# A change to a kernel

A Trainium2 kernel in Tile. Each change is traced through the code before it is run; then its result is given, and at the end why.

## The inputs

From the reference program:

~~~python
D_MODEL = 1024
BATCH = 1
SEQ = 512
DEPTH = 1
GRID_W = 64
CTX_LEN = 256
EPS = 1e-6
MLA_HEADS = 4
MLA_Q_LORA = 256
MLA_KV_LORA = 128
MLA_NOPE = 128
MLA_ROPE = 64
MLA_V = 128
MLA_WIDTH = MLA_HEADS * MLA_V
ROPE_BASE = 10000.0
ATTN_BLOCK = 128
HG_HEADS = 4
HG_K = 128
HG_V = 64
HG_WIDTH = HG_HEADS * HG_V
HG_CHUNK = 64
FN_GROUPS = 4
FN_GROUP_DIM = 64
FN_WIDTH = FN_GROUPS * FN_GROUP_DIM
MIX_WIDTH = MLA_WIDTH + HG_WIDTH + FN_WIDTH
FFN_HIDDEN = -(-8 * D_MODEL // (3 * 256)) * 256
O_CQ = 0
O_CKV = O_CQ + MLA_Q_LORA
O_KR = O_CKV + MLA_KV_LORA
O_HQ = O_KR + MLA_ROPE
O_HFF = O_HQ + HG_HEADS * HG_K
O_HFB = O_HFF + HG_HEADS * HG_K
O_HI = O_HFB + HG_HEADS * HG_K
O_HG = O_HI + HG_WIDTH
O_FN = O_HG + HG_WIDTH
IN_WIDTH = O_FN + FN_WIDTH
DEPTH_2 = 2
D_FF = 4 * D_MODEL
NORM_EPS = 1e-6
N_EVEN = (DEPTH_2 + 1) // 2
N_ODD = DEPTH_2 // 2
GDN_HEADS = 8
GDN_HEAD_DIM = 64
GDN_WIDTH = GDN_HEADS * GDN_HEAD_DIM
GDN_CONV = 4
GDN_CHUNK = 64
SC_CONV = 3
NSA_HEADS = 16
def setup_inputs(seed=0):
    out = dict(first_inputs(seed))
    for name, value in second_inputs(seed + 1).items():
        if name != "x":
            out[name + "_2"] = value
    return out
def setup_inputs(seed=0):
    import zlib
    import numpy as np
    out = dict(_drawn_inputs(seed))
    spreads = {}
    factors = {'norm1_g': 4.46,
     'q_norm_g': 8.0,
     'kv_norm_g': 8.0,
     'hg_norm_g': 7.572,
     'mix_norm_2': 38.477,
     'mlp_norm_2': 200.0,
     'final_norm_2': 190.141,
     'ev_o_norm_2': 200.0,
     'od_cmp_pos_2': 200.0,
     'norm2_g': 8.0,
     'od_cmp_k_w1_2': 23.272,
     'od_cmp_k_w2_2': 23.176,
     'od_w_in_2': 8.0,
     'od_cmp_v_w1_2': 8.0,
     'od_cmp_v_w2_2': 8.0,
     'od_w_out_2': 8.0}
    for name, (base, spread) in spreads.items():
        noise = np.random.default_rng([zlib.crc32(name.encode()), seed]).standard_normal(out[name].shape)
        drawn = base * np.exp(spread * noise) if base else spread * noise
        out[name] = jnp.asarray(drawn.astype(out[name].dtype))
    for name, factor in factors.items():
        out[name] = (out[name] * factor).astype(out[name].dtype)
    return out
~~~

## The kernel

This version passes the check below. Parts that the changes do not touch are left out, as marked.

~~~python
# ... lines 1 to 5 stand in the diff
from concourse import mybir
F32 = mybir.dt.float32
F32R = mybir.dt.float32r
U32 = mybir.dt.uint32
I32 = mybir.dt.int32
AF = mybir.ActivationFunctionType
OP = mybir.AluOpType
AX = mybir.AxisListType
PSUM = bass.MemoryType.PSUM
D = 1024
T = 512
# ... lines 17 to 42 left out
NCST = _cst_cols()
NCST2 = _cst2_cols()
TAB = ["mcos", "msin"]
class Body:
    def __init__(self, tc, I, O, dbg=None, stop=None):
        self.tc, self.nc, self.I, self.O = tc, tc.nc, I, O
        self.dbg = dbg or {}
        self.stop = stop
        self.side, self.ticks, self.done = [], 1, set()
    def pool(self, name, bufs, **k):
        return self.es.enter_context(self.tc.tile_pool(name=name, bufs=bufs, reuse_waits="tile", **k))
    def tags(self, **k):
        for n, bufs in k.items():
            self.pools[n] = self.pool(n, bufs)
    def psum(self, **k):
        for n, bufs in k.items():
            self.pools[n] = self.pool(n, bufs, space=PSUM)
    def t(self, tag, shape, dtype=F32, name=None):
        return self.pools[tag].tile(list(shape), dtype, name=name or tag, tag=tag)
    def sm(self, shape, dtype=F32, name="sm"):
        return self.psm_.tile(shape, dtype, name=name, tag="sm")
    def bank(self, shape=(128, 512), name="bk", tag="b"):
        return self.pools[tag].tile(list(shape), F32, name=name, tag=tag)
    def bank2(self, shape=(128, 1024), name="bb"):
        return self.pools["bb"].tile(list(shape), F32, name=name, tag="bb")
    def debug(self, name, ap, dst=None):
        if name in self.dbg:
            d = self.O[name] if dst is None else dst(self.O[name])
            self.nc.sync.dma_start(d, ap)
    def split(self, hi, lo, src):
        self.nc.scalar.copy(hi, src)
        self.nc.vector.tensor_tensor(lo, src, hi.bitcast(F32), OP.subtract)
    def wload(self, name, idx, kt, w, eng=None):
        nc = self.nc
        n = kt * w
        self.tick()
        raw = self.praw.tile([128, n], F32, name="raw", tag="raw")
        nc.sync.dma_start(raw, self.I[name][idx])
        hi = self.phi.tile([128, n], F32R, name="whi", tag="whi")
        lo = self.plo.tile([128, n], F32R, name="wlo", tag="wlo")
        nc.scalar.copy(hi, raw)
        (eng or nc.vector).tensor_tensor(lo, raw, hi.bitcast(F32), OP.subtract)
        return hi.rearrange("p (k w) -> p k w", k=kt), lo.rearrange("p (k w) -> p k w", k=kt)
    def tick(self):
        for _ in range(self.ticks):
            if self.side:
                self.side.pop(0)()
# ... lines 90 to 94 left out
    def fmg(self, out, W, c0, cn, h, cols=slice(None)):
        wh, wl = W
        kt = wh.shape[1]
        for k in range(kt):
            self.mm3(out, wh[:, k, c0:c0 + cn], wl[:, k, c0:c0 + cn], h[0](k)[:, cols], h[1](k)[:, cols],
                     k == 0, k == kt - 1)
            yield
    def fm(self, *a, **k):
# ... lines 103 to 109 stand in the diff
            try:
                d = next(e[1])
                e[0] = d if isinstance(d, str) else n + d
            except StopIteration:
                self.lights.remove(e)
        def force():
            light(next(e for e in self.lights if due(e, True)))
        with self.tc.manual_schedule(engines={mybir.EngineType.PE}):
            for need in heavy:
                n += 1
                for e in list(self.lights):
                    if due(e):
                        light(e)
                while need and need not in self.done:
# ... lines 124 to 135 stand in the diff
        nc = self.nc
        nc.vector.tensor_scalar(v, ss, 1.0 / n, 1e-6, op0=OP.mult, op1=OP.add)
        nc.vector.tensor_scalar(r.bitcast(I32), v.bitcast(I32), -0.5, float(0x5f3759df), op0=OP.mult, op1=OP.add)
        for _ in range(3):
            nc.vector.tensor_tensor(a, r, r, OP.mult)
# ... lines 141 to 143 left out
    def rsq_sm(self, ss, n, w):
        t = self.prs.tile([128, 3, 8], F32, name="rs", tag="rs")
        return self.rsq(ss, n, *[t[:, i, :w] for i in range(3)])
    def by_token(self, out, sq, n=1, sel=None):
        w = sq(0).shape[1] // 128
        sel = self.ones[:, 0:1] if sel is None else sel
# ... lines 150 to 154 left out
    def spread(self, out, r, D, lhs=None):
        w = r.shape[1]
        lhs = self.ones if lhs is None else lhs
        self.nc.vector.tensor_tensor(D.rearrange("p (t i) -> p t i", t=w), self.ident[:, None, :].to_broadcast([128, w, 128]),
                                     r[:, :, None].to_broadcast([128, w, 128]), OP.mult)
# ... lines 160 to 162 left out
    def vcol(self, n, i=None):
        v, (o, w) = (self.vec, VEC[n]) if n in VEC else (self.vec2, VEC2[n])
        return v[:, o:o + w] if i is None else v[:, o + i:o + i + 1]
    def phase(self):
        st = ExitStack()
        self.es = st
        return st
    def run(self):
        with ExitStack() as es:
            self.es = es
            self.pools = {}
            self.pc = self.pool("cst", 1)
# ... lines 175 to 177 left out
            self.psm_ = self.pool("sm", 12)
            self.prs = self.pool("rs", 2)
            self.tags(s=12, w=5)
            for ph in (self.block1, self.ffn1, self.gdn, self.mlp0, self.nsa, self.mlp1):
                if ph == self.ffn1:
                    self.pn = self.pool("pn", 1)
                    cst2 = self.pn.tile([128, NCST2], F32, name="cst2")
                    self.nc.sync.dma_start(cst2, self.I["cst2"])
                    self.vec2 = self.pn.tile([128, NV2], F32, name="vec2")
# ... lines 187 to 192 stand in the diff
                    return
    def block1(self):
        self.tags(hp0=3, hp1=3, hw0=4, hw1=4, st0=3, st1=3, fc=2, V=2, o=4)
        self.p1 = self.pool("p1", 1)
        outer = self.es
        with self.phase():
            self.psum(b=2, hb0=1, hb1=1, bb=2)
            self.block1_in(self.start())
        with self.phase():
            self.psum(b=2, bb=3)
# ... lines 203 to 205 left out
    def mod_piece(self, pm, g, k, half):
        nc = self.nc
        raw = self.praw.tile([128, 1024], F32, name="raw", tag="raw")
        c = g * 2048 + half * 1024
        nc.sync.dma_start(raw, self.I["w_mod"][k * 128:(k + 1) * 128, c:c + 1024])
        for j in range(2):
            q = 32 * (2 * half + j)
            nc.tensor.matmul(pm[q:q + 32, :], self.cs[:, k, :], raw[:, j * 512:(j + 1) * 512], start=k == 0, stop=k == 7)
    def mod_turn(self, pm, g):
        nc = self.nc
        sm = self.t("w", [128, 512], name="mods")
        nc.vector.tensor_copy(sm, pm)
        pt = self.bank((128, 4, 128), name="pmt")
# ... lines 219 to 225 left out
    def start(self):
        nc, I = self.nc, self.I
        self.vec = self.pc.tile([128, NV], F32, name="vec")
        nc.sync.dma_start(self.vec, I["vec"])
        xt, ct = [self.t("s", [128, 4, 512]) for _ in range(2)], self.t("s", [128, 8, 256])
# ... lines 231 to 234 left out
        self.cs = self.p1.tile([128, 8, 32], F32, name="cs")
# ... lines 236 to 240 left out
        self.ident = c("ident")
# ... lines 242 to 277 left out
        G = self.p1.tile([128, 8, 2], F32, name="G1")
# ... lines 279 to 297 left out
    def block1_in(self, modulate_ctx):
# ... lines 299 to 302 left out
        def gates(d, blk):
            F, FC = self.t("s", [128, 4, 4, 128], name="F"), self.t("fc", [128, 2, 4, 128])
            for m in range(4):
                W = self.wload("w_in", blk + m, 8, 128)
# ... lines 307 to 312 left out
        def project(blk, h, evac):
            W = self.wload("w_in", blk, 8, 128)
            z = self.bank(name="z")
            self.fm(z, W, 0, 128, h)
            evac(z)
# ... lines 318 to 322 left out
        def token_major(blk, n, evac):
            W = [self.wload("w_tm", blk + i, 4, 256) for i in range(2)]
            for t in range(n):
                z = self.bank(name="zt")[:, :256]
                for i in range(2):
                    self.tm(z, W[i], self.hx if t < 4 else self.hc, slice((t % 4) * 128, (t % 4) * 128 + 128),
                            k0=4 * i, last=i == 1)
                evac(t, z)
        def latent():
            t = self.t("s", [128, 2, 768], name="ckv")
            self.ckv, self.kr = t[:, 0], t[:, 1]
            for m, dst in ((0, self.ckv), (1, self.kr)):
                W = self.wload("w_in", 12 + m, 8, 128)
# ... lines 336 to 367 left out
    def hg_levels(self, d, KB, QA, F, n, score):
# ... lines 369 to 372 left out
        for l in range(7):
# ... lines 374 to 377 left out
            nb = n * 64 // m
# ... lines 379 to 394 left out
        pt = self.bank((128, 4, 128), name="kbt", tag=f"hb{d}")
        for h in range(4):
            nc.tensor.transpose(pt[:, h], KBc[:, h], self.ident)
        kt = self.t(f"hw{d}", [128, 4, 128], name="kt")
# ... lines 399 to 415 left out
        S = None
        for c in ((0, 1), (1, 0))[d]:
            S = self.hg_advance(d, KC[:, c], self.V(4 + c), Tt[:, c], S)
        F, Q = flat(F4), flat(self.Q)
# ... lines 420 to 487 left out
        cat = self.t("s", [128, 2, 2, 512], F32R, name="cat")
# ... lines 489 to 525 left out
        W = self.wload("w_fourier", 0, 2, 256)
        cat = self.t("s", [128, 2, 2, 512], F32R, name="cat")
# ... lines 528 to 539 left out
    def mla_prepare(self):
# ... lines 541 to 547 left out
        ss = self.bank2(name="ss")
# ... lines 549 to 562 left out
        KS = self.t("s", [128, 2, 768], F32R, name="KS")
        KS = [KS[:, 0], KS[:, 1]]
        self.split(KS[0], KS[1], self.kr)
        q = [lambda k: qn[:, 0, k], lambda k: qn[:, 1, k]]
        W = self.wload("w_uqr", 0, 2, 256)
        QS = self.t("s", [128, 4, 512], F32R, name="QS")
# ... lines 569 to 579 left out
        self.kvn, self.qn, self.KS, self.QS = kvn, q, KS, QS
    def mla(self):
        nc = self.nc
        kvn, q, KS, QS = self.kvn, self.qn, self.KS, self.QS
        W = self.wload("w_ukv", 0, 1, 1024)
# ... lines 585 to 592 left out
        def head(h):
            K = self.t("s", [128, 2, 768], F32R, name="KN")
# ... lines 595 to 601 left out
            QN = QNs[-1][:, h % 2]
# ... lines 603 to 607 left out
        for h in range(4):
            if h % 2 == 0:
                cat = self.t("s", [128, 2, 2, 512], F32R, name="cat")
                self.cat_at.append([cat[:, 0], cat[:, 1]])
            K, QN = nxt
# ... lines 613 to 615 left out
    def mla_head(self, h, K, KS, QN, QS, mV, ohi, olo):
        nc = self.nc
        scale = 1.0 / math.sqrt(192.0)
        for qt in range(4):
            t = slice(qt * 128, qt * 128 + 128)
            S = self.bank2(name="S")
# ... lines 622 to 628 left out
            P = self.t("hp0", [128, 768], name="P")
# ... lines 630 to 632 left out
            pt = S.rearrange("p (j t) -> p j t", j=8)
            for j in range(6):
                nc.tensor.transpose(pt[:, j], P[:, j * 128:(j + 1) * 128], self.ident)
            PT = self.t("hp1", [128, 6, 128], name="PTs")
# ... lines 637 to 641 left out
    def block1_out(self):
        nc = self.nc
        self.cat = [lambda k, i=i: (self.cat_at[k // 2][i] if k < 4 else (self.cat_hg, self.cat_fn)[k // 2 - 2][i])[:, k % 2]
                    for i in range(2)]
# ... lines 646 to 650 left out
        for m in range(8):
            W = self.wload("w_out", m, 8, 128)
# ... lines 653 to 657 left out
        ps = self.bank2(name="ss")[:, :512]
# ... lines 659 to 661 left out
        G = self.pc.tile([128, 8], F32, name="G2")
# ... lines 663 to 681 left out
    def mlp(self, groups, hidden, down, evac):
# ... lines 683 to 687 left out
        def go_down(c, hid):
            for q in range(4):
                W = self.wload(*down(c, q), 256)
# ... lines 691 to 702 left out
    def prenorm(self, k, acc):
# ... lines 704 to 706 left out
        nc.vector.scalar_tensor_tensor(self.h[1](k), x, g, self.h[0](k).bitcast(F32), op0=OP.mult, op1=OP.subtract)
        for a, s in acc:
            self.sumsq(a, x, k, 1.0 if s is None else s[:, k:k + 1])
    def nt(self, name):
        return self.pn.tile([128, 512], F32, name=name, tag=name)
    @property
    def rB(self):
        for _ in self.rB_steps():
            pass
        return self._rB
    def rB_steps(self):
        if callable(self._rB):
# ... lines 719 to 725 stand in the diff
            self.done.add("rB")
        self._rB = f
    def spread_sb(self, ps, r, name):
        self.spread(ps, r, self.nt("rv"))
        t = self.nt(name)
        self.nc.scalar.copy(t, ps)
        return t
    def ffn1(self):
        nc = self.nc
        self.psum(b=2, c=4, ss=2)
        acc = [self.nt("acc"), self.nt("rv")]
        g = self.pc.tile([128, 8], F32, name="G3")
        nc.vector.tensor_tensor(g, self.vcol("fng"), self.vcol("mixn")[:, :8], OP.mult)
        groups = [[20, 21]] + [list(range(i, i + 4)) for i in range(0, 20, 4)]
        def hidden(j, hi, lo):
            z = [self.bank(name="gu", tag="c") for _ in range(2)]
            if j == groups[0][0]:
                W = [self.wload("w_gu", 2 * j + i, 8, 128) for i in range(2)]
# ... lines 744 to 746 left out
            else:
                for i in range(2):
                    self.fm(z[i], self.wload("w_gu", 2 * j + i, 8, 128), 0, 128, self.h)
# ... lines 750 to 761 left out
        def f():
            ps = self.bank(name="ss", tag="g")
            s0, s1 = self.by_token(ps, lambda k: acc[0]), self.by_token(ps[:, 4:], lambda k: acc[1])
            r = self.rsq_sm(s0, D, 4)
            v = self.sm([128, 4])
            nc.vector.tensor_tensor(v, r, r, OP.mult)
            nc.vector.tensor_tensor(v, v, s1, OP.mult)
            rB = self.rsq_sm(v, D, 4)
            nc.vector.tensor_tensor(rB, rB, r, OP.mult)
            yield 8
            self._rB = self.spread_sb(ps, rB, "rB")
            self.done.add("rB")
            yield "f2"
            ps = self.bank(name="rs", tag="g")
            self.spread(ps, r, self.t("w", [128, 512], name="rv"))
            rx = self.nt("acc")
            nc.scalar.copy(rx, ps)
            for k in range(8):
                nc.vector.scalar_tensor_tensor(self.x(k), self.x(k), self.vcol("fng", k), rx, op0=OP.mult, op1=OP.mult)
        self._rB = f
    def gdn(self):
        nc = self.nc
        self.tags(cv=2, p=8, t2=5, l=5, S=1)
        self.psum(b=2, g=3, sc=2, lv=1)
        self.pv = self.pool("vv", 1)
        self.wq, self.half, self.ke, self.cb, self.cat = [], [], [], [], []
        def heavy():
            yield from self.front_first()
            for n in "z0 z1 f1 z2 f2 z3 f3 s0 s1 s2 s3".split():
                yield from {"f": self.front, "z": self.silu_z, "s": self.short_conv}[n[0]](int(n[1]))
            self.done.add("h")
            yield "r0"
            self.cats = [lambda k, i=i: (self.cb[i] if k < 4 else self.cat[i])[:, k % 4] for i in range(2)]
            yield from self.mix_part("ev_out", self.cats)
# ... lines 796 to 812 left out
    def mix_part(self, w, c):
        for m in range(8):
            z = self.bank(name="z")
            yield from self.fmg(z, self.wload(w, m, 6, 128), 0, 128, c)
            self.nc.vector.tensor_tensor(self.x(m), self.x(m), z, OP.add)
    def mix_out(self, w, c, layer, n=1):
        nc = self.nc
        acc = self.nt("acc")
        for m in range(8):
            if m % n == 0:
                W = self.wload(*w(m))
            z = self.bank(name="z")
            self.fm(z, W, m % n * 128, 128, c)
            nc.vector.tensor_tensor(self.x(m), self.x(m), z, OP.add)
            self.debug(f"x2m_{layer}", self.x(m), lambda o: o[:, m])
            if m == 0:
                self.gains(self.vcol("mlpn")[:, 8 * layer:8 * layer + 8])
            self.prenorm(m, [(acc, None)])
        self.norm_of(acc)
    def sv(self, n, name):
        return self.pv.tile([128, n], F32, name=name, tag=name)
    def narrow(self, name, w, out, tag="b"):
        nc = self.nc
        raw = self.praw.tile([128, 8, w], F32, name="raw", tag="raw")
        nc.sync.dma_start(raw, self.I[name][0].rearrange("p (k w) -> p k w", k=8))
        W = self.phi.tile([128, 8, 2, w], F32R, name="whi", tag="whi")
        self.split(W[:, :, 0], W[:, :, 1], raw)
        z = self.bank(name="zn", tag=tag)[:2 * w]
        for k in range(8):
            for i in range(2):
                nc.tensor.matmul(z, W[:, k].rearrange("p i w -> p (i w)"), self.h[i](k), start=k + i == 0, stop=k + i == 8)
            yield 1
        yield "rB"
        t = self.t("w", [128, 512], name="nw")[:2 * w]
        nc.vector.tensor_tensor(t, z, self.rB[:2 * w], OP.mult)
        yield 2
        pt = self.bank((128, 4, 128), name="nt", tag=tag)
        for k in range(4):
            nc.tensor.transpose(pt[:, k, :2 * w], t[:, k * 128:(k + 1) * 128], self.ident[:2 * w, :2 * w])
        c = out.shape[2]
        nc.scalar.copy(out, pt[:, :, :c])
        nc.vector.tensor_tensor(out, out, pt[:, :, w:w + c], OP.add)
# ... lines 855 to 868 left out
        nc.scalar.activation(e, e, AF.Exp, scale=-1.0)
# ... lines 870 to 912 left out
    def spawn(self, g):
        self.lights.append([0, g])
# ... lines 915 to 960 left out
        def turn(src, n="tr"):
            pt = self.bank(name=n, tag="g")
            for t in range(4):
                c = slice(t * 128, t * 128 + 128)
                nc.tensor.transpose(pt[:, c], src[:, c], self.ident)
            return pt
        ss = self.sv(16, f"ss{p % 2}").rearrange("p (i c) -> p i c", i=2)
# ... lines 968 to 985 left out
        kb, qs, qg = [self.t("t2", [128, 512], name=n) for n in ("kb", "qs", "qg")]
# ... lines 987 to 995 left out
        pt = turn(qg)
# ... lines 997 to 1028 left out
        MC, Y, X, V = L
# ... lines 1030 to 1056 left out
        ps = self.bank((128, 16, 32), name="lv", tag="lv")
# ... lines 1058 to 1066 left out
        ps = self.bank((128, 16, 32), name="lv", tag="lv")
# ... lines 1068 to 1080 left out
    def scan(self, hf):
# ... lines 1082 to 1087 left out
        kn, U, Y, A = tok(KN), tok(VB), MT.rearrange("p b (a t i) -> p b a t i", a=2, t=4),             AT.rearrange("p b (a t i) -> p b a t i", a=2, t=4)
# ... lines 1089 to 1115 left out
        O = tok(MT)
        S = self.t("S", [128, 2, 2, 64])
        nc.gpsimd.memset(S, 0.0)
        for c in range(8):
# ... lines 1120 to 1127 left out
            if c < 7:
                su = self.bank((128, 2, 64), name="su", tag="sc")
# ... lines 1130 to 1158 left out
    def readout(self, hf):
        nc = self.nc
        O = self.half[hf][2]
        ss = self.sv(16, f"os{hf}")
# ... lines 1163 to 1171 left out
        for pr in range(2):
# ... lines 1173 to 1175 left out
            pt = self.bank(name="oT", tag="g")
# ... lines 1177 to 1205 left out
    def mlp2(self, layer, finish):
        nc = self.nc
        def hidden(j, hi, lo):
            W = self.wload("w_up", 32 * layer + j, 8, 128)
# ... lines 1210 to 1221 left out
    def mlp0(self):
        self.psum(b=2, c=5)
        acc = []
        def finish(m):
            self.debug("x2_1", self.x(m), lambda o: o[:, m])
            if m == 0:
                acc.append(self.nt("acc"))
                self.gains(self.vcol("mixn")[:, 8:])
            self.prenorm(m, [(acc[0], None)])
        self.mlp2(0, finish)
        self.norm_of(acc[0])
    def mlp1(self):
        nc = self.nc
        self.psum(b=2, c=5)
        self.tags(out=2)
        acc = []
        def finish(m):
            x = self.x(m)
            if m == 0:
                acc.append(self.nt("acc"))
            self.sumsq(acc[0], x, m)
            nc.scalar.activation(x, x, AF.Copy, scale=self.vcol("fn2", m))
        self.mlp2(1, finish)
        ss = self.bank((128, 4), name="ss")
        r = self.rsq_sm(self.by_token(ss, lambda k: acc[0]), D, 4)
        for t in range(4):
            o = self.t("out", [128, 1024])
            for i in range(2):
                pt = self.bank((128, 4, 128), name="xt", tag="c")
                for k in range(4):
                    nc.tensor.transpose(pt[:, k], self.x(4 * i + k)[:, t * 128:(t + 1) * 128], self.ident)
                d = o[:, 512 * i:512 * i + 512]
                src = pt.rearrange("p k c -> p (k c)")
                if i:
                    nc.scalar.activation(d, src, AF.Copy, scale=r[:, t:t + 1])
                else:
                    nc.vector.tensor_scalar(d, src, r[:, t:t + 1], None, op0=OP.mult)
# ... lines 1259 to 1266 stand in the diff
        self.c3 = lambda n: c3[:, CST3[n][0]:CST3[n][0] + CST3[n][1]]
# ... lines 1268 to 1364 stand in the diff
    def nsa_rope(self, x):
        nc = self.nc
        y, t = [self.t("w", [128, 512], name=n) for n in ("ry", "rt")]
        nc.vector.stream_shuffle(y, x, [i ^ 8 if i < 16 else i for i in range(32)])
        nc.gpsimd.tensor_tensor(t, x, self.tab[:, 0], OP.mult)
        nc.gpsimd.tensor_tensor(y, y, self.tab[:, 1], OP.mult)
        nc.vector.tensor_tensor(t, t, y, OP.add)
        return t
    def nsa_query(self, x):
        nc = self.nc
        t = self.nsa_rope(x)
        Q = []
        for a in range(2):
            q = self.t("qs", [128, 512], F32R, name="QS")
            r, o = slice(64 * a, 64 * a + 64), slice(64 - 64 * a, 128 - 64 * a)
            nc.scalar.copy(q[r], t[r])
            nc.vector.tensor_tensor(q[o], t[r], q[r].bitcast(F32), OP.subtract)
            Q.append(q)
# ... lines 1383 to 1395 stand in the diff
        self.KC = self.sv(128, "KC").rearrange("p (g n) -> p g n", g=4)
        self.VC = self.sv(256, "VC").rearrange("p (g d) -> p g d", g=4)
        for i in range(2):
            pm = [self.bank((128, 4, 31), name="hid", tag="S") for _ in range(2)]
            for q in range(4):
                w1 = self.praw.tile([128, 4, 256], F32, name="w1", tag="raw")
                nc.sync.dma_start(w1, self.I["w_c1"][4 * i + q].rearrange("p (k c) -> p k c", k=4))
                for k in range(4):
                    j = 4 * q + k
                    x = self.t("w", [128, 4, 31], name="blk")
# ... lines 1406 to 1496 stand in the diff
        W = W[:, order]
    K, N = W.shape
    out = []
    for k0 in range(0, K, kt * 128):
        for n0 in range(0, N, w):
            out.append(W[k0:k0 + kt * 128, n0:n0 + w].reshape(kt, 128, w).transpose(1, 0, 2).reshape(128, kt * w))
    return np.ascontiguousarray(np.stack(out))
def _constants(np):
    c, c2 = np.zeros((128, NCST), np.float32), np.zeros((128, NCST2), np.float32)
    def put(n, a):
        d, (o, w) = (c, CST[n]) if n in CST else (c2, CST2[n])
        d[:, o:o + w] = a.reshape(128, -1)
    p = np.arange(128)
    put("ident", np.eye(128))
# ... lines 1511 to 1516 left out
        same = s // (2 * b) == t // (2 * b)
# ... lines 1518 to 1532 left out
    rows, col = np.repeat(np.arange(8), 64), np.tile(np.arange(64), 8)
# ... lines 1534 to 1552 left out
    nrope = np.zeros((128, 2, 512), np.float32)
# ... lines 1554 to 1559 left out
def arrays(inp):
    import numpy as np
    g = lambda n: np.asarray(inp[n])
    fm = lambda a: np.asarray(a).reshape(-1, 128).T
    A = dict(_constants(np))
# ... lines 1565 to 1596 left out
    A["w_tm"] = np.concatenate([_blocks(np, w[:, n:n + 256], kt=4) for n in (HI, FN)])
    A["w_fourier"] = _blocks(np, g("w_fourier")[0], kt=2)
    uq = np.arange(768).reshape(4, 192)
    A["w_uqn"] = _blocks(np, g("w_uq")[0], list(uq[:, :128].ravel()), kt=2, w=512)
    A["w_uqr"] = _blocks(np, g("w_uq")[0], list(uq[:, 128:].ravel()), kt=2, w=256)
    ukv = np.arange(1024).reshape(4, 256)
    A["w_ukv"] = _blocks(np, g("w_ukv")[0], list(ukv[:, :128].ravel()) + list(ukv[:, 128:].ravel()), kt=1, w=1024)
    A["w_out"] = _blocks(np, g("w_out")[0], w=128)
    gu = np.arange(2 * FF1).reshape(2, -1, 128).transpose(1, 0, 2).ravel()
    A["w_gu"] = _blocks(np, g("w_gate_up")[0], gu, w=128)
    A["w_down"] = _blocks(np, g("w_down")[0][:2560], kt=4)
    A["w_down_t"] = _blocks(np, g("w_down")[0][2560:], kt=2)
# ... lines 1609 to 1611 left out
    A["w_ev"] = _blocks(np, w, order, w=128)
    A["w_ab"] = _blocks(np, np.concatenate([w[:, 2048:2064], np.zeros((D, 16), np.float32)], 1), w=32)
    A["w_up"] = np.concatenate([_blocks(np, a, w=128) for a in g("w_up_2")])
    A["w_down_2"] = np.concatenate([_blocks(np, a, kt=4) for a in g("w_down_2")])
    w2 = g("od_w_in_2")[0]
    n = lambda i: r(1024 + 256 * i, 256)
    A["w_od"] = _blocks(np, w2, r(0, 1024) + n(0) + n(1) + n(2) + n(4), w=128)
    A["w_nv"] = np.concatenate([_blocks(np, w2, n(i), kt=4) for i in (3, 5)])
    A["w_gl"] = _blocks(np, np.concatenate([w2[:, 2560:], np.zeros((D, 16), np.float32)], 1), w=64)
# ... lines 1621 to 1627 stand in the diff
    return {k: np.ascontiguousarray(a) for k, a in A.items()}
def kernel(**inputs):
    import concourse.bacc as bacc
    from concourse.bass_utils import run_bass_kernel_spmd
    A = arrays(inputs)
    nc = bacc.Bacc("TRN2", target_bir_lowering=False, num_devices=1)
    I = {k: nc.dram_tensor("in_" + k, a.shape, mybir.dt.from_np(a.dtype), kind="ExternalInput").ap() for k, a in A.items()}
    O = {"o": nc.dram_tensor("out_o", (T, D), F32, kind="ExternalOutput").ap()}
    with tile.TileContext(nc, schedule_with_timeline_sim=True) as tc:
        Body(tc, I, O).run()
    r = run_bass_kernel_spmd(nc, [{"in_" + k: a for k, a in A.items()}], core_ids=[0])
    return r.results[0]["out_o"].reshape(1, T, D)
~~~

## The check

Each version is built for the chip and then run in the instruction-level simulator with its race detector on. The run must end, and the outputs must be finite and agree with the reference within bounds. A version can fail by a data race, a semaphore race, a deadlock, NaN or inf, wrong values, a read of memory that it has not written, or a refusal by the build. The simulator fills memory that was never written with NaN and refuses most reads of bytes that still belong to an earlier tile. Tile gives a tile its slot at its first write; tiles of one tag take their slots in the order in which the code first writes them, while other ready work may be reordered; a deadlock over slots is found when the kernel is built. The race detector takes semaphore waits and drains, with what follows from them, as order. Queue order serves between TensorE's matmuls and transposes, except in the row-tile case below; on another engine it does not order a compute instruction's write after an earlier compute instruction's read, whatever the distance. It also counts as data races, when nothing orders them, two engines on one PSUM bank and 32-partition quadrant, reads included; two matmuls from different row tiles of one tiling mode into one bank and quadrant; and two Pool instructions in which different Q7 cores both read or both write the same 16 partitions, the cores being counted from each operand's start partition. A wait on an engine's compute instruction covers its earlier compute instructions. Most reads of SBUF or PSUM bytes last written under another tensor's name are refused, padding included.

## Change 1, to the kernel above

~~~diff
--- before.py
+++ after.py
@@ -1,5 +1,4 @@
 import math
-DELAY, NP, NPT, NQ = 2, 4, 4, 5
 from contextlib import ExitStack
 import concourse.bass as bass
 import concourse.tile as tile
@@ -103,7 +102,7 @@
         for _ in self.fmg(*a, **k):
             pass
     def weave(self, heavy, lights):
-        n, self.lights = 0, [[0, g] for g in lights]
+        n, self.lights, self.done = 0, [[0, g] for g in lights], set()
         def due(e, force=False):
             return e[0] in self.done if isinstance(e[0], str) else force or e[0] <= n
         def light(e):
@@ -124,12 +123,17 @@
                     force()
             while self.lights:
                 force()
-    def tm(self, out, W, h, rows, cols=slice(None), k0=0, last=True):
+    def tm(self, *a, **k):
+        for _ in self.tmg(*a, **k):
+            pass
+    def tmg(self, out, W, h, rows, cols=slice(None), k0=0, last=True):
         wh, wl = W
         kt = wh.shape[1]
         for k in range(kt):
             self.mm3(out, h[0](k0 + k)[:, rows], h[1](k0 + k)[:, rows], wh[:, k, cols], wl[:, k, cols],
                      k0 + k == 0, last and k == kt - 1)
+            if k % 2:
+                yield
     def parts(self, hi, lo, n):
         return [lambda k: hi[k // n][:, k % n], lambda k: lo[k // n][:, k % n]]
     def rsq(self, ss, n, v, r, a):
@@ -187,6 +191,7 @@
                     self.nc.sync.dma_start(self.vec2, self.I["vec2"])
                     self.c = lambda n: cst2[:, CST2[n][0]:CST2[n][0] + CST2[n][1]]
                 with self.phase():
+                    self.pools.pop("pt", None)
                     ph()
                 self.es = es
                 if self.stop == ph.__name__:
@@ -719,7 +724,7 @@
             yield from self._rB()
     def norm_of(self, acc):
         def f():
-            ps = self.bank(name="ss")
+            ps = self.bank(name="ss", tag="pt" if "pt" in self.pools else "b")
             self.rt = self.rsq(self.by_token(ps, lambda k: acc), D, *[self.pn.tile([128, 4], F32, name=n, tag=n) for n in ("r4v", "r4", "r4a")])
             yield 5
             self._rB = self.spread_sb(ps, self.rt, "rB")
@@ -1259,8 +1264,8 @@
             nc.sync.dma_start(self.O["o"][t * 128:(t + 1) * 128, :], o)
     def nsa(self):
         nc = self.nc
-        self.tags(cat=3, P=NP, PT=NPT, q=2, qs=NQ, pc=1)
-        self.psum(S=5, b=2, o=1)
+        self.tags(cat=2, P=4, PT=3, q=2, qs=5, pc=2, o=2, ev=2)
+        self.psum(S=3, b=2, pt=2, ov=1)
         self.pv = self.pool("vv", 1)
         c3 = self.sv(384, "cst3")
         nc.sync.dma_start(c3, self.I["cst3"])
@@ -1268,97 +1273,164 @@
         self.mI = self.pv.tile([128, 2, 128], F32R, name="mI")
         nc.scalar.copy(self.mI[:, 0], self.ident)
         nc.scalar.copy(self.mI[:, 1], self.c3("causal"))
-        tab = self.t("s", [128, 2, 512], name="tab")
-        nc.sync.dma_start(tab, self.I["nrope"])
-        self.tab = tab
-        X = [self.t("s", [128, 4, 512], name="X2") for _ in range(2)]
-        for i in range(2):
-            for m in range(2):
-                t = self.nsa_proj(8 + 2 * i + m, None, "w", "S")
+        self.tab = self.t("s", [128, 2, 512], name="tab")
+        nc.sync.dma_start(self.tab, self.I["nrope"])
+        self.X = [self.t("s", [128, 4, 512], name="X2") for _ in range(2)]
+        self.VA = self.t("s", [128, 2, 4, 256], name="VA")
+        self.KS, self.X1, self.Q1, self.PcT, self.RG, self.cat = [], {}, {}, {}, {}, []
+        def project(p):
+            self.X1[p] = yield from self.nsa_proj(p, None, "q")
+            self.done.add(f"x{p}")
+            self.Q1[p] = self.nsa_query(self.X1[p])
+            self.done.add(f"q{p}")
+        def heavy():
+            yield from self.nsa_first()
+            self.r8 = self.nt("rv")
+            nc.vector.tensor_scalar(self.r8, self.rB, 0.125, None, op0=OP.mult)
+            yield from project(0)
+            yield from self.nsa_v(0)
+            yield from self.nsa_v(1)
+            yield from project(1)
+            for i in range(2):
+                yield from self.nsa_k(0, i)
+            for p in range(2, 6):
+                yield from project(p)
+            yield "cmp"
+            for i in range(2):
+                yield from self.nsa_k(1, i)
+            for p in range(6, 8):
+                yield from project(p)
+            self.done.add("h")
+            yield "cat5"
+            yield from self.mix_part("od_out", [lambda k, i=i: self.cat[k][:, i] for i in range(2)])
+        self.weave(heavy(), [self.nsa_gates(), self.compress(self.X), self.nsa_units()] + [self.nsa_blocks(g) for g in range(4)])
+        for k in range(8):
+            self.debug("nsa", self.cat[k][:, 0].bitcast(F32), lambda o: o[:, k])
+        self.mix_out(lambda m: ("od_out2", m // 2, 2, 256), [lambda k, i=i: self.cat[6 + k][:, i] for i in range(2)], 1, 2)
+    def nsa_first(self):
+        nc = self.nc
+        z = [self.bank(name="z", tag=t) for t in "bbSS"]
+        for i in range(4):
+            yield from self.fmg(z[i], self.wload("w_od", 8 + i, 8, 128), 0, 128, self.h)
+            if i == 0:
+                self.spawn(self.rB_steps())
+                continue
+            yield "rB"
+            for j in [0, 1] if i == 1 else [i]:
+                t = self.t("w", [128, 512], name="np")
+                nc.vector.tensor_tensor(t, z[j], self.rB, OP.mult)
                 for a in range(2):
-                    r, g = slice(64 * a, 64 * a + 64), 2 * m + a
-                    (nc.vector.tensor_copy if a else nc.scalar.copy)(X[i][:64, g], t[r])
-                    (nc.scalar.copy if a else nc.vector.tensor_copy)(X[i][64:, g, :511], t[r, 1:])
-        self.nsa_gates()
-        self.r8 = self.nt("rv")
-        nc.vector.tensor_scalar(self.r8, self.rB, 0.125, None, op0=OP.mult)
-        VA = self.VA = self.t("s", [128, 2, 4, 256], name="VA")
-        self.KS = []
-        def values(i):
-            W = [self.wload("w_nv", 2 * i + j, 4, 256) for j in range(2)]
-            for t in range(4):
-                z = self.bank(name="zv")[:, :256]
-                for j in range(2):
-                    self.tm(z, W[j], self.h, slice(t * 128, t * 128 + 128), k0=4 * j, last=j == 1)
-                nc.vector.tensor_scalar(VA[:, i, t], z, self.rt[:, t:t + 1], None, op0=OP.mult)
-        def keys(half, i):
-            if i == 0:
-                self.KS += [self.t("s", [128, 2, 2, 512], F32R, name="KS") for _ in range(2)]
-            t = self.nsa_rope(self.nsa_proj(12 + 2 * i + half, self.r8, "w"))
-            for a in range(2):
-                K = self.KS[2 * half + a]
-                r, o = slice(64 * a, 64 * a + 64), slice(64 - 64 * a, 128 - 64 * a)
-                hi, lo = K[:, 0, i], K[:, 1, i]
-                nc.scalar.copy(hi[r], t[r])
-                nc.scalar.copy(hi[o], t[r])
-                nc.vector.tensor_tensor(lo[r], t[r], hi[r].bitcast(F32), OP.subtract)
-                nc.vector.tensor_copy(lo[o], lo[r].bitcast(F32))
-        X1, Q1 = {}, {}
-        def project(p):
-            X1[p] = self.nsa_proj(p, None, "q", eng=nc.gpsimd)
-        def turn(p):
-            Q1[p] = self.nsa_query(X1[p])
-        pc = {}
-        def scores(g):
-            pc[g] = self.nsa_compressed(g, [X1[2 * g], X1[2 * g + 1]])
-        work = [[(project, 0), (turn, 0)], [(project, 1), (turn, 1)], [(values, 0)], [(keys, 0, 0)],
-                [(scores, 0), (keys, 0, 1)], [(values, 1)], [(keys, 1, 0)], [(keys, 1, 1)]]
-        for _ in self.compress(X):
-            for f, *a in work.pop(0):
-                f(*a)
-        PcT = {0: self.nsa_turned(pc[0])}
-        self.cat, O = [], {}
-        def first(g, j):
-            O[g, j] = self.bank(name="o", tag="o")
-            for a in range(2):
-                i = 2 * j + a
-                nc.tensor.matmul(O[g, j][64 * a:64 * a + 64], self.VC[32 * i:32 * i + 32, g], PcT[g][32 * i:32 * i + 32],
-                                 start=True, stop=False)
-        def last(g, j):
-            cat = self.t("cat" if g < 3 else "s", [128, 2, 2, 512], F32R, name="cat") if j == 0 else self.cats
-            self.cats = cat
-            self.cat.append(cat[:, j])
-            self.split(cat[:, j, 0], cat[:, j, 1], O.pop((g, j)))
-        def turned(g):
-            PcT[g] = self.nsa_turned(pc[g])
+                    X, r, g = self.X[j // 2], slice(64 * a, 64 * a + 64), 2 * (j % 2) + a
+                    (nc.vector.tensor_copy if a else nc.scalar.copy)(X[:64, g], t[r])
+                    (nc.scalar.copy if a else nc.vector.tensor_copy)(X[64:, g, :511], t[r, 1:])
+        self.done.add("X")
+    def nsa_v(self, i):
+        W = [self.wload("w_nv", 2 * i + j, 4, 256) for j in range(2)]
+        for t in range(4):
+            z = self.bank(name="zv")[:, :256]
+            for j in range(2):
+                yield from self.tmg(z, W[j], self.h, slice(t * 128, t * 128 + 128), k0=4 * j, last=j == 1)
+            self.nc.vector.tensor_scalar(self.VA[:, i, t], z, self.rt[:, t:t + 1], None, op0=OP.mult)
+    def nsa_k(self, half, i):
+        nc = self.nc
+        if i == 0:
+            self.KS += [self.t("s", [128, 2, 2, 512], F32R, name="KS") for _ in range(2)]
+        t = self.nsa_rope((yield from self.nsa_proj(12 + 2 * i + half, self.r8, "w")))
+        for a in range(2):
+            K = self.KS[2 * half + a]
+            r, o = slice(64 * a, 64 * a + 64), slice(64 - 64 * a, 128 - 64 * a)
+            hi, lo = K[:, 0, i], K[:, 1, i]
+            nc.scalar.copy(hi[r], t[r])
+            nc.scalar.copy(hi[o], t[r])
+            nc.vector.tensor_tensor(lo[r], t[r], hi[r].bitcast(F32), OP.subtract)
+            nc.vector.tensor_copy(lo[o], lo[r].bitcast(F32))
+        self.done.add(f"k{half}{i}")
+    def nsa_blocks(self, g):
+        for n in (f"x{2 * g + 1}", "cmp0", "gates"):
+            yield n
+        P = yield from self.nsa_compressed(g, [self.X1[2 * g], self.X1[2 * g + 1]])
+        yield 10
+        self.PcT[g] = self.nsa_turned(P)
+        self.done.add(f"b{g}")
+    def nsa_units(self):
+        nc = self.nc
         units = [(g, j, qt, a, u) for g in range(4) for j in range(2) for qt in range(4) for a in range(2)
                  for u in ([(0, 1)] if qt < 2 else [(0,), (1,)])]
-        ahead = {(0, 1): [(project, 0)], (0, 3): [(project, 1)], (1, 1): [(scores, None)], (1, 2): [(turn, 0)],
-                 (1, 3): [(turned, None), (turn, 1)]}
-        late = []
-        def finish():
-            (g, j, qt, a, u), st = late.pop(0)
-            if (qt, a) == (0, 0):
-                first(g, j)
-            self.nsa_values(g, a, qt, u, st, O[g, j])
-            if (qt, a, u) == (3, 1, (1,)):
-                last(g, j)
-        for n, (g, j, qt, a, u) in enumerate(units):
-            late.append((units[n], self.nsa_unit(g, 4 * g + 2 * j + a, qt, u, Q1[2 * g + j][a])))
-            if len(late) > DELAY:
-                finish()
-            if g < 3 and a == 1 and u[-1] == 1:
-                for f, k in ahead.get((j, qt), []):
-                    f(g + 1 if k is None else 2 * g + 2 + k)
-        while late:
-            finish()
-        for k in range(8):
-            self.debug("nsa", self.cat[k][:, 0].bitcast(F32), lambda o: o[:, k])
-        self.mix_out(lambda m: ("od_out", m, 8, 128), [lambda k, i=i: self.cat[k][:, i] for i in range(2)], 1)
+        P, PT, todo = {}, {}, []
+        def scores(n):
+            g, j, qt, a, u = units[n]
+            if (qt, a, u[0]) == (0, 0, 0):
+                self.su = self.sv(16, f"su{j}").rearrange("p (t a i) -> p t a i", t=4, a=2)
+            P[n] = self.nsa_unit(g, qt, u, self.Q1[2 * g + j][a], self.su[:, qt, a])
+            if (a, u[-1]) == (1, 1):
+                h = 4 * g + 2 * j
+                nc.vector.reciprocal(self.su[:, qt], self.su[:, qt])
+                nc.vector.tensor_tensor(self.RG[g][:, qt, 2 * j:2 * j + 2, 1:], self.su[:, qt], self.G[:, qt, h:h + 2, 1:], OP.mult)
+        def turn(n):
+            _, _, qt, a, u = units[n]
+            pt = self.bank((128, 4, 128), name="pt", tag="pt")
+            PT[n] = self.t("PT", [128, 4, 128])
+            p, m = P.pop(n), qt + 1
+            for x in range(len(u)):
+                for k in range(m):
+                    nc.tensor.transpose(pt[:, x * m + k], p[:, x, k * 128:(k + 1) * 128], self.ident)
+            nb = len(u) * m
+            (nc.vector.tensor_copy if n % 2 else nc.scalar.copy)(PT[n][:, :nb], pt[:, :nb])
+        def values(n):
+            g, j, qt, a, u = units[n]
+            if (a, u[0]) == (0, 0):
+                self.ov = self.bank((128, 2, 3, 64), name="ov", tag="ov")
+                for i in range(2):
+                    r = slice(64 * j + 32 * i, 64 * j + 32 * i + 32)
+                    nc.tensor.matmul(self.ov[:, i, 0], self.PcT[g][r, qt * 128:qt * 128 + 128], self.VC[r, g], start=True, stop=True)
+            o, p = self.ov, PT.pop(n)
+            for x, i in enumerate(u):
+                for k in range(qt + 1):
+                    nc.tensor.matmul(o[:, a, 1 + i], p[:, x * (qt + 1) + k], self.VA[:, i, k, g * 64:g * 64 + 64], start=k == 0, stop=k == qt)
+            if (a, u[-1]) == (1, 1):
+                if qt == 0:
+                    self.to = self.t("o", [128, 4, 2, 64], name="to")
+                to, t = self.to, self.t("ev", [128, 2, 3, 64])
+                nc.vector.tensor_tensor(t, o, self.RG[g][:, qt, 2 * j:2 * j + 2, :, None].to_broadcast([128, 2, 3, 64]), OP.mult)
+                nc.gpsimd.tensor_tensor(to[:, qt], t[:, :, 0], t[:, :, 1], OP.add)
+                nc.gpsimd.tensor_tensor(to[:, qt], to[:, qt], t[:, :, 2], OP.add)
+                if qt == 3:
+                    todo.append((n + 4, g, j, to))
+        def out(g, j, to):
+            if j == 0:
+                self.ct = self.t("cat" if g < 2 else "s", [128, 2, 2, 512], F32R, name="cat")
+            pt = self.bank((128, 4, 128), name="pt", tag="pt")
+            for t in range(4):
+                nc.tensor.transpose(pt[:, t], to[:, t].rearrange("p a d -> p (a d)"), self.ident)
+            c = self.ct[:, j]
+            self.cat.append(c)
+            self.split(c[:, 0], c[:, 1], pt.rearrange("p t q -> p (t q)"))
+            self.done.add(f"cat{2 * g + j}")
+        def ready(n):
+            if n < len(units):
+                g, j = units[n][:2]
+                for x in (f"k{g // 2}1", f"q{2 * g + j}", f"b{g}"):
+                    if x not in self.done:
+                        yield x
+                scores(n)
+        for n in range(3):
+            yield from ready(n)
+            yield 1
+        for n in range(len(units) + 1):
+            if n < len(units):
+                turn(n)
+            if n:
+                values(n - 1)
+            yield from ready(n + 3)
+            while todo and (todo[0][0] <= n or n == len(units)):
+                if todo[0][1] == 2 and "h" not in self.done:
+                    yield "h"
+                out(*todo.pop(0)[1:])
+            yield 1
     def nsa_proj(self, blk, r, tag, bank="b", eng=None):
         W = self.wload("w_od", blk, 8, 128, eng)
         z = self.bank(name="z", tag=bank)
-        self.fm(z, W, 0, 128, self.h)
+        yield from self.fmg(z, W, 0, 128, self.h)
         t = self.t(tag, [128, 512], name="np")
         self.nc.vector.tensor_tensor(t, z, self.rB if r is None else r, OP.mult)
         return t
@@ -1383,13 +1455,15 @@
         return Q
     def nsa_gates(self):
         nc = self.nc
+        yield 10
         G = self.sv(192, "G").rearrange("p (t c) -> p t c", t=4)
-        for _ in self.narrow("w_gl", 64, G):
-            pass
+        yield from self.narrow("w_gl", 64, G, "pt")
         nc.scalar.activation(G, G, AF.Sigmoid)
         self.G = G.rearrange("p t (h b) -> p t h b", b=3)
+        self.done.add("gates")
     def compress(self, X):
         nc = self.nc
+        yield "X"
         w2 = self.t("pc", [128, 384], name="w2")
         nc.sync.dma_start(w2, self.I["w_c2"])
         w2k, w2v = w2[:, :256].rearrange("p (k c) -> p k c", k=2), w2[:, 256:].rearrange("p (k c) -> p k c", k=2)
@@ -1406,91 +1480,72 @@
                     nc.vector.tensor_scalar(x, X[i][:, :, 2 * j:2 * j + 481:16], self.vcol("cpos", j), None, op0=OP.add)
                     for m in range(2):
                         nc.tensor.matmul(pm[m], w1[:, k, m * 128:m * 128 + 128], x, start=j == 0, stop=j == 15)
-                yield
+                    yield 1
             H = self.t("w", [128, 2, 4, 32], name="hid")
             nc.gpsimd.memset(H, 0.0)
             for m in range(2):
                 nc.scalar.activation(H[:, m, :, :31], pm[m], AF.Silu)
-            ps = self.bank((128, 4, 128), name="c2")
+            yield 3
+            ps = self.bank((128, 4, 128), name="c2", tag="pt")
             if i == 0:
                 for m in range(2):
                     nc.tensor.matmul(ps[:, 0], w2k[:, m], H[:, m].rearrange("p g n -> p (g n)"), start=m == 0, stop=m == 1)
                 nc.scalar.activation(self.KC, ps[:, 0].rearrange("p (g n) -> p g n", g=4), AF.Copy, scale=0.125)
+                self.done.add("cmp0")
             else:
                 for j in range(4):
                     for g in range(4):
                         for m in range(2):
                             nc.tensor.matmul(ps[32 * j:32 * j + 32, g, :64], H[:, m, g], w2v[:, m], start=m == 0, stop=m == 1)
                 nc.scalar.copy(self.VC, ps[:, :, :64])
+        self.done.add("cmp")
     def nsa_compressed(self, g, cur):
         nc = self.nc
         P = self.t("w", [128, 4, 4, 32], name="Pc")
         mask = lambda n, h: self.c3(n).rearrange("p (t n) -> p t n", t=4)[:, :, None, :].to_broadcast([128, 4, h, 32])
         for a in range(2):
             r = slice(64 * a, 64 * a + 64)
-            ps = self.bank((128, 4, 2, 32), name="cs")
+            ps = self.bank((128, 4, 2, 32), name="cs", tag="pt")
             for j in range(2):
                 for t in range(4):
                     nc.tensor.matmul(ps[:, t, j], cur[j][r, t * 128:(t + 1) * 128], self.KC[r, g], start=True, stop=True)
             nc.vector.tensor_tensor(P.rearrange("p t (j a) n -> p t j a n", a=2)[:, :, :, a], ps, mask("cmask", 2), OP.min)
+            yield 1
         m = self.sv(64, "cm").rearrange("p (i c) -> p i c", i=4)
+        RG = self.RG[g] = self.sv(48, f"RG{g % 2}").rearrange("p (t h b) -> p t h b", t=4, h=4)
         P3 = P.rearrange("p t h n -> p (t h) n")
-        b = lambda a: a[:, :, None].to_broadcast([128, 16, 32])
         nc.vector.tensor_reduce(m[:, 0], P3, axis=AX.X, op=OP.max, negate=True)
-        nc.vector.tensor_tensor(P3, P3, b(m[:, 0]), OP.add)
+        nc.vector.tensor_tensor(P3, P3, m[:, 0, :, None].to_broadcast([128, 16, 32]), OP.add)
         nc.scalar.activation(P3, P3, AF.Exp)
         nc.vector.tensor_tensor(P, P, mask("cvalid", 4), OP.mult)
         nc.vector.reduce_sum(m[:, 1], P3, AX.X)
         nc.vector.tensor_scalar(m[:, 1], m[:, 1], 1e-30, None, op0=OP.max)
         nc.vector.reciprocal(m[:, 2], m[:, 1])
-        t4 = lambda a: a.rearrange("p (t h) -> p t h", t=4)
-        nc.vector.tensor_tensor(t4(m[:, 3]), t4(m[:, 2]), self.G[:, :, 4 * g:4 * g + 4, 0], OP.mult)
-        nc.vector.tensor_tensor(P3, P3, b(m[:, 3]), OP.mult)
+        nc.vector.tensor_tensor(RG[:, :, :, 0], m[:, 2].rearrange("p (t h) -> p t h", t=4), self.G[:, :, 4 * g:4 * g + 4, 0], OP.mult)
         return P
     def nsa_turned(self, P):
         nc = self.nc
-        pt = self.bank((128, 4, 128), name="ct")
+        pt = self.bank((128, 4, 128), name="ct", tag="pt")
         for t in range(4):
             nc.tensor.transpose(pt[:, t], P[:, t].rearrange("p h n -> p (h n)"), self.ident)
         T = self.t("pc", [128, 512], name="PcT")
         nc.scalar.copy(T, pt.rearrange("p t q -> p (t q)"))
         return T
-    def nsa_unit(self, g, h, qt, u, Q):
+    def nsa_unit(self, g, qt, u, Q, su):
         nc = self.nc
         n, w = 128 * (qt + 1), len(u)
         t = slice(128 * qt, n)
-        m = self.sm([128, 4, 2], name="nm")
+        m = self.sm([128, 2], name="nm")
         S = self.bank((128, w, 512 // w), name="S", tag="S")
         for x, i in enumerate(u):
             for j in range(2):
                 nc.tensor.matmul(S[:, x, :n], Q[:, t], self.KS[g][:, j, i, :n], start=j == 0, stop=False)
             nc.tensor.matmul(S[:, x, t], self.mI[:, 0], self.mI[:, 1], start=False, stop=True)
-        us = slice(u[0], u[-1] + 1)
-        nc.vector.tensor_reduce(m[:, 0, us], S[:, :, :n], axis=AX.X, op=OP.max, negate=True)
+        nc.vector.tensor_reduce(m[:, :w], S[:, :, :n], axis=AX.X, op=OP.max, negate=True)
         P = self.t("P", [128, w, 512 // w])
         for x, i in enumerate(u):
-            nc.scalar.activation(P[:, x, :n], S[:, x, :n], AF.Exp, bias=m[:, 0, i:i + 1], accum_out=m[:, 1, i:i + 1])
-        nc.vector.reciprocal(m[:, 2, us], m[:, 1, us])
-        nc.vector.tensor_tensor(m[:, 3, us], m[:, 2, us], self.G[:, qt, h, 1:3][:, us], OP.mult)
-        for x, i in enumerate(u):
-            if i == 0:
-                nc.vector.tensor_scalar(P[:, x, :n], P[:, x, :n], m[:, 3, i:i + 1], None, op0=OP.mult)
-            else:
-                nc.gpsimd.tensor_tensor(P[:, x, :n], P[:, x, :n], m[:, 3, i:i + 1].to_broadcast([128, n]), OP.mult)
+            nc.scalar.activation(P[:, x, :n], S[:, x, :n], AF.Exp, bias=m[:, x:x + 1], accum_out=su[:, i:i + 1])
         return P
-    def nsa_values(self, g, a, qt, u, P, o):
-        nc = self.nc
-        pt = self.bank((128, 4, 128), name="pt")
-        PT = self.t("PT", [128, 4, 128])
-        blocks = [(x, i, k) for x, i in enumerate(u) for k in range(qt + 1)]
-        for y, (x, i, k) in enumerate(blocks):
-            nc.tensor.transpose(pt[:, y], P[:, x, k * 128:(k + 1) * 128], self.ident)
-        nb = len(blocks)
-        (nc.vector.tensor_copy if qt == 2 else nc.scalar.copy)(PT[:, :nb], pt[:, :nb])
-        r, t = slice(64 * a, 64 * a + 64), slice(128 * qt, 128 * qt + 128)
-        for y, (x, i, k) in enumerate(blocks):
-            nc.tensor.matmul(o[r, t], self.VA[:, i, k, g * 64:g * 64 + 64], PT[:, y], start=False,
-                             stop=qt == 3 and i == 1 and k == 3)
 def _blocks(np, W, order=None, kt=8, w=256):
     W = np.asarray(W)
     if order is not None:
@@ -1621,7 +1676,9 @@
     A["w_c1"] = np.concatenate([_blocks(np, g(f"od_cmp_{c}_w1_2")[0], kt=4) for c in "kv"])
     k2, v2 = (g(f"od_cmp_{c}_w2_2")[0] for c in "kv")
     A["w_c2"] = np.concatenate([_blocks(np, np.concatenate([k2, k2], 1), kt=2, w=128)[0], _blocks(np, v2, kt=2, w=64)[0]], 1)
-    A["od_out"] = _blocks(np, g("od_w_out_2")[0], w=128)
+    w = g("od_w_out_2")[0]
+    A["od_out"] = _blocks(np, w[:768], kt=6, w=128)
+    A["od_out2"] = _blocks(np, w[768:], kt=2)
     w = g("ev_w_out_2")[0]
     A["ev_out"] = _blocks(np, np.concatenate([w[512:], w[:256]]), kt=6, w=128)
     A["ev_out2"] = _blocks(np, w[256:512], kt=2)
~~~

### Trace

1. Hunks in order.
- Constants `DELAY, NP, NPT, NQ` go.
- `weave` resets `self.done`.
- `tm` wraps a generator `tmg`.
- `run` pops pool `pt` at each phase.
- `norm_of` takes its bank from `pt` when that pool exists.
- `nsa`: SBUF tags `cat=2, P=4, PT=3, q=2, qs=5, pc=2, o=2, ev=2`; PSUM `S=3, b=2, pt=2, ov=1`; the work becomes `heavy` plus seven lights; `values` writes a new `ov` tile.
- `nsa_proj`, `nsa_gates`, `compress`, `nsa_compressed` yield, and the last three move banks to `pt`; new `RG0`/`RG1`, `su0`/`su1`.
- `nsa_values` goes; `od_out` splits into `od_out` and `od_out2`.

2. PSUM count. S 3 + b 2 + pt 2 + ov 1 = 8 banks. `ov` is 2·3·64·4 = 1536 bytes per partition, so it is one tile in one bank. The count fits.

3. Weights. `w[:768]` with kt=6, w=128 gives 8 blocks, and `mix_part` loads `wload(w, m, 6, 128)` for m = 0..7 against `cat[0..5]`. `w[768:]` with kt=2, w=256 gives 4 blocks; `mix_out` with n=2 loads block `m // 2` and columns `m % 2 * 128`, against `cat[6 + k]`. Shapes agree.

4. Is `rB` ready in `nsa_first`? `self.done` is now empty at the start of `weave`. At i=0 `rB_steps` is spawned; at i=1 heavy yields "rB" and forces lights until `norm_of`'s `f` adds it. That `f` runs inside the nsa phase, where `pt` exists. `z[0]`, `z[1]` (tag b) are drained at i=1 and `z[2]`, `z[3]` use S. `narrow` starts at count 10 with a `pt` bank and waits on "rB" holding it; `ss` took the other slot at about count 9. Two slots, two tiles, and `ss` is freed by the copy in `spread_sb`. No cycle there.

5. Slots of `q` (2). `X1[2g]` and `X1[2g+1]` are read by `nsa_compressed(g)`, which needs "cmp0". `project(2)` writes a third `q` tile and needs `X1[0]` released. Counting heavy yields: `nsa_first` about 35, `project(0)` 43, each `nsa_v` 16 (4 tiles × 2 × 2), so 75, `project(1)` 83, two `nsa_k` 99, the matmuls of `project(2)` end near 107. `compress` starts near 36, takes 16 single steps, then `yield 3`, so "cmp0" is set near 56. `nsa_blocks(0)` passes its three strings and issues both halves by about 88, before `project(2)` evacuates. For g=1, "x3" is set, the strings take three steps, the halves two more, inside the 8 steps of `project(4)`. This closes on the counts, though the `weave` lines shown only partly fix them.

6. Slots of `qs` (5). Each `nsa_query` writes two tiles. Q1[0], Q1[1] take four; Q1[2] (near 107) takes the fifth and needs Q1[0][0] released. Its last reader is `scores` of unit (0,0,3,0,(1,)), unit 9. Units need "k01", set at 99, then advance one per heavy step; unit 9 is traced near 109. So `nc.scalar.copy(q[r], t[r])` for the sixth tile is traced before those scores. PE order is manual, while ScalarE work may be reordered. `project(3)` writes a further pair 8 steps later, when units consume one pair per 12 steps, so heavy runs ahead of the units. The z banks of heavy are drained by VectorE into `q`, and the rope tiles in `w` (5) wait on `qs`. A slot deadlock at build is possible here; it depends on unprinted `weave` lines and is not established.

7. Slots of `pc` (2). `w2` and `PcT[0]` fill it; `w2` is released after "cmp". `PcT[1]` takes that slot. `PcT[2]` needs `PcT[0]` released after `values(23)`. `nsa_turned` puts its transposes on PE in a `pt` bank, near count 150 for g=2 ("x5" near 131, plus steps, plus `yield 10`). Units at that time are near 40, past 23. For g=3, "x7" comes near 163, the turn near 180, unit about 70, past 47. The slot is free each time.

8. `RG` and `su`. `RG[g][..., 0]` is written in `nsa_compressed`, `[..., 1:]` in `scores`, and `ready` demands `b{g}` first. `RG0` for g=2 is written near 137 and needs g=0's last `values(23)`, near 128. `su[:, qt]` gets all four entries: u=(0,1) writes two per a, or u=(0,), (1,) one each, before the reciprocal at `(a, u[-1]) == (1, 1)`. Written before read.

9. `ov` groups and written-bits. Each group writes partitions 0-127 with `start=k == 0`, and each group ends before the next starts: the two compressed matmuls, then `o[:, a, 1 + i]`. The Trainium skill, "PSUM — Partial Sum Buffer", states that a first matmul clears bits over the bank and not data, so finished groups keep their values. All six 64-column regions are written before the VectorE multiply.

10. Do the compressed matmuls in `values` share a bank across row tiles? The lines are `r = slice(64 * j + 32 * i, 64 * j + 32 * i + 32)` and `nc.tensor.matmul(self.ov[:, i, 0], self.PcT[g][r, ...], self.VC[r, g], start=True, stop=True)`.
- First trip, n=0 (g=0, j=0, qt=0): i=0 contracts over partitions 0-31, i=1 over 32-63.
- Trip j=1: rows 64-95, then 96-127.
- The Trainium skill, "TensorE: Matmul & The Clock Gate", states that the row position comes from the operands' start partition, so these are row tiles 0 and 32, both K=32, M=128: one tiling mode.
- Outputs: `ov[:, 0, 0]` is bytes 0-255 and `ov[:, 1, 0]` bytes 768-1023 of the same bank, on partitions 0-127, so all four quadrants are shared.

11. What orders the pair? They are consecutive in the `for i` loop with no instruction of another engine between. The second needs the same `PcT[g]`, `VC` and `ov` slot as the first, so its inputs give it no wait on the first. Both are TensorE writes to one tile, which get queue order only, and the check does not accept queue order across row tiles. The PSUM page of the skill says software must keep different row tiles off one bank at the same time.

12. The removed `first` wrote `O[g, j][64 * a:64 * a + 64]`: rows 32i went to partitions 0-63 for a=0 and 64-127 for a=1, disjoint quadrants. The new layout puts tokens on partitions, which removes that separation. By contrast `nsa_compressed` still takes a fresh bank for each 64-row `a`, and `compress` writes `ps[32 * j:...]` as column tiles with K=128.

13. Remaining. The GpSimd adds read `t` and `to` in SBUF, all from partition 0. `to[:, 0..3]` is complete before `out`. VectorE reads one PSUM input in the multiply by `RG`. `cat` for g=2, 3 comes from tag `s`, g=2 held until "h".

14. Weighing. Step 6 leaves a possible slot deadlock at build, which would come first but rests on unprinted lines. Steps 10 and 11 show a fault on every schedule: at `values(0)` two K=32 matmuls from row tiles 0 and 32 write one bank and the same quadrants with nothing but queue order. The forecast is a data race there.

Verdict before the run: it fails with a data race (chance of passing: 10 in 100).

### Result

The version failed with a data race.

~~~text
PsumBankConflict: PSUM bank conflict (core 0): PE WRITE(ov_13863) and the earlier PE WRITE(ov_13863) both use PSUM bank 7, partitions 0-31, and nothing orders them: the earlier instruction is PE instruction #9073 and engine PE is only synchronized with PE instructions through #9047. PSUM collision: two Tensor Engine matmuls from different row tiles (stationary operands at SBUF partitions 0 and 32, tiling mode 32x128) write the same PSUM bank quadrant (partitions 0-127 and 0-127) without ordering. The PE array runs different row tiles of one tiling mode concurrently; on trn2 this is NRT error 1004 (PSUM_COLLISION) at 4 or more fp32 columns per matmul and silently wrong sums at 1-2 columns.
Prior Instruction I-13864 :  PE Matmult out=[dt.float32@ov_13863_set:[[384, 128], [1, 64]]] in=[dt.float32@VC_13137_set:[[256, 32], [1, 64]], dt.float32@PcT_13757_set:[[512, 32], [1, 128]]] start_tensor_calc=True stop_tensor_calc=True tile_size=(32, 128) tile_position=(0, 0) 
Current Instruction I-13865 :  PE Matmult out=[dt.float32@ov_13863_set+192:[[384, 128], [1, 64]]] in=[dt.float32@VC_13137_set+8192:[[256, 32], [1, 64]], dt.float32@PcT_13757_set+16384:[[512, 32], [1, 128]]] start_tensor_calc=True stop_tensor_calc=True tile_size=(32, 128) tile_position=(32, 0) 
~~~

## Trying a fix

Steps 10 to 12 found this: I-13864 and I-13865 are the two trips of `for i in range(2)` in `values(0)`, row tiles (0, 0) and (32, 0) of mode 32x128, writing `ov` at offsets 0 and 192 in bank 7, with PE synchronized only through #9047.

~~~diff
--- before.py
+++ after.py
@@ -1274,5 +1274,7 @@
         nc.scalar.copy(self.mI[:, 0], self.ident)
         nc.scalar.copy(self.mI[:, 1], self.c3("causal"))
-        self.tab = self.t("s", [128, 2, 512], name="tab")
+        tab = self.t("s", [128, 3, 512], name="tab")
+        self.tab = tab[:, :2]
+        self.VC = tab[:, 2].rearrange("p (g i d) -> p g i d", g=4, i=2)
         nc.sync.dma_start(self.tab, self.I["nrope"])
         self.X = [self.t("s", [128, 4, 512], name="X2") for _ in range(2)]
@@ -1381,7 +1383,6 @@
             if (a, u[0]) == (0, 0):
                 self.ov = self.bank((128, 2, 3, 64), name="ov", tag="ov")
-                for i in range(2):
-                    r = slice(64 * j + 32 * i, 64 * j + 32 * i + 32)
-                    nc.tensor.matmul(self.ov[:, i, 0], self.PcT[g][r, qt * 128:qt * 128 + 128], self.VC[r, g], start=True, stop=True)
+                r = slice(64 * j, 64 * j + 64)
+                nc.tensor.matmul(self.ov[:, :, 0], self.PcT[g][r, qt * 128:qt * 128 + 128], self.VC[r, g], start=True, stop=True)
             o, p = self.ov, PT.pop(n)
             for x, i in enumerate(u):
@@ -1469,5 +1470,5 @@
         w2k, w2v = w2[:, :256].rearrange("p (k c) -> p k c", k=2), w2[:, 256:].rearrange("p (k c) -> p k c", k=2)
         self.KC = self.sv(128, "KC").rearrange("p (g n) -> p g n", g=4)
-        self.VC = self.sv(256, "VC").rearrange("p (g d) -> p g d", g=4)
+        nc.gpsimd.memset(self.VC, 0.0)
         for i in range(2):
             pm = [self.bank((128, 4, 31), name="hid", tag="S") for _ in range(2)]
@@ -1498,5 +1499,7 @@
                         for m in range(2):
                             nc.tensor.matmul(ps[32 * j:32 * j + 32, g, :64], H[:, m, g], w2v[:, m], start=m == 0, stop=m == 1)
-                nc.scalar.copy(self.VC, ps[:, :, :64])
+                for j in range(4):
+                    r = slice(32 * j, 32 * j + 32)
+                    nc.scalar.copy(self.VC[r, :, j % 2], ps[r, :, :64])
         self.done.add("cmp")
     def nsa_compressed(self, g, cur):
~~~

One K=64 matmul against a block-diagonal `VC` now writes both heads, so no second row tile of its tiling mode meets it in the bank; the zeros cancel the other head. Successive `ov` tiles are parted by the VectorE multiply. `VC` takes 512 unused columns of the `tab` slot, costing no space but holding that slot to the last `values` that reads `VC`; other slots of tag `s` should still serve the late `cat` tiles. A hidden race elsewhere remains the larger risk. Chance of passing: 77 in 100.

The patched version passed the check.

The run confirms that the patched version builds, ends and agrees with the reference; it was not run on a chip. The patch cures the fault: one matmul replaces the racing pair, and nothing of the change's weave is given up. It adds a `memset`, splits one copy into four, and holds the `tab` slot until the last `values` that reads `VC`. Placing `VC` in that slot was not tested apart from the matmul. The printed lines show no second place to mend.

## Why change 1 failed

The deciding rule is the one that the message states: different row tiles of one tiling mode must not write one bank and quadrant at the same time, and disjoint columns do not help. Before the change, `first` also issued two row tiles into one bank, but `O[g, j][64 * a:64 * a + 64]` kept them in disjoint quadrants. A chip would be harmed too (not run): each matmul writes 64 fp32 columns, above the 4 at which error 1004 is stated.

The trace in hindsight. Steps 10 and 11 decided it, and the run bore them out. Some statements elsewhere are false. Steps 5 and 6 call `weave` only partly printed, but the kernel and the diff's context lines together print all of it. Each yield of `heavy` adds one to `n`, so step 5's counts up to 99 hold, and so does step 6's "units consume one pair per 12 steps". Step 4 starts `narrow` one early: `nsa_gates` yields 10 at count 1, so it resumes at 11; "rB" is set at 14, so the yield of "rB" at 17 forces nothing. Step 8's "near 128" is false: the units wait on "b1" from 124 to 131, so `values(23)` comes at 134, still before `RG0` is written for g=2 at 136. Step 7's "near 180" is false: `yield "cat5"` forces the lights at count 165, and the turn for g=3 comes there, with unit 72 waiting on "b3", still past 47. Step 7 also names `values(23)` as what frees `PcT[0]`: only units with `(a, u[0]) == (0, 0)` read it, so its last reader is `values(20)`, at 124, and the slot is still free in time. Step 6's possible slot deadlock on `qs` is settled: the build went through, and the patched version keeps `qs=5` and the same `heavy`, so it has no such fault.

To carry over. When a change moves small-K matmuls to a new output layout, list for each pair with no wait between the start partition of the operands and the bank and quadrants written. Different row tiles of one tiling mode into one bank and quadrant need a cure such as separate banks, disjoint quadrants, a wait or an explicit drain, or one merged matmul.
